# A change to a kernel

A Trainium2 kernel in Tile. Each change is traced through the code before it is run; then its result is given, and at the end why.

## The inputs

From the reference program:

~~~python
D_MODEL = 1024
BATCH = 1
SEQ = 1024
DEPTH = 1
CHUNK = 64
GMLP_BLOCK = 128
GMLP_GROUPS = 4
GMLP_GROUP_WIDTH = 128
GMLP_WIDTH = GMLP_GROUPS * GMLP_GROUP_WIDTH
MLA_HEADS = 8
QK_NOPE_DIM = 64
QK_ROPE_DIM = 32
QK_HEAD_DIM = QK_NOPE_DIM + QK_ROPE_DIM
V_HEAD_DIM = 64
Q_LORA_RANK = 256
KV_LORA_RANK = 128
MLA_WIDTH = MLA_HEADS * V_HEAD_DIM
MIX_WIDTH = GMLP_WIDTH + MLA_WIDTH
ROPE_THETA = 10000.0
Q_BLOCK = 128
IN_PROJ_OFFSETS = (512, 1024, 1280, 1408)
IN_PROJ_WIDTH = 1440
FFN_HIDDEN = 2816
RMS_EPS = 1e-6
kernel_name = "hybrid_gmlp_mla_macaron_block"
_first_inputs = setup_inputs
_narrow_inputs = setup_inputs
~~~

The reference program's inputs, by name, type and shape:

~~~text
x: float32 [1, 1024, 1024]
positions: int32 [1, 1024]
ffn1_norm: float32 [1, 1024]
ffn1_w_gate: float32 [1, 1024, 2816]
ffn1_w_up: float32 [1, 1024, 2816]
ffn1_w_down: float32 [1, 2816, 1024]
mix_norm: float32 [1, 1024]
w_in: float32 [1, 1024, 1440]
gmlp_v_norm: float32 [1, 4, 128]
gmlp_w_s: float32 [1, 4, 128, 128]
gmlp_b_s: float32 [1, 4, 128]
q_latent_norm: float32 [1, 256]
w_uq: float32 [1, 256, 768]
kv_latent_norm: float32 [1, 128]
w_ukv: float32 [1, 128, 1024]
q_head_norm: float32 [1, 96]
k_head_norm: float32 [1, 96]
gmlp_out_norm: float32 [1, 512]
mla_out_norm: float32 [1, 512]
w_out: float32 [1, 1024, 1024]
ffn2_norm: float32 [1, 1024]
ffn2_w_gate: float32 [1, 1024, 2816]
ffn2_w_up: float32 [1, 1024, 2816]
ffn2_w_down: float32 [1, 2816, 1024]
final_norm: float32 [1, 1024]
~~~

## The kernel

This version passes the check below. Parts that the changes do not touch are left out, as marked.

~~~python
# ... lines 1 to 4 stand in the diff
import concourse.tile as tile
from concourse import mybir
from concourse.masks import make_identity
F32 = mybir.dt.float32
F32R = mybir.dt.float32r
BF16 = mybir.dt.bfloat16
I32 = mybir.dt.int32
AF = mybir.ActivationFunctionType
# ... lines 13 to 16 left out
P = 128
D = 1024
KD = D // P
S = 1024
NT = S // P
FH = 2816
NF = FH // P
GW = 512
H = 8
DN, DR, DV = 64, 32, 64
DQ = DN + DR
QL, KL = 256, 128
LAT = QL + KL + DR
LATS = ((0, QL), (QL, QL + KL), (QL + KL, LAT))
EPS = 1e-6
QSCALE = float(np.float32(DQ) ** np.float32(-0.5))
# ... lines 33 to 36 left out
def pieces(value, bits, count):
    out = []
    for _ in range(count):
# ... lines 40 to 49 left out
        out.append(float(p))
        value -= p
    return out
def f(ap):
    return ap.bitcast(F32)
class View:
    __slots__ = ("buf",)
    def __init__(self, buf):
        self.buf = buf
    def __getitem__(self, index):
# ... lines 60 to 62 left out
    rearrange = bitcast = unsqueeze = to_broadcast = _same
class Recorder:
    def __init__(self, dry, step):
        self.dry, self.step = dry, step
    def __getattr__(self, name):
        def issue(*args, **kwargs):
            d = self.dry
# ... lines 70 to 76 stand in the diff
        self.clock, self.bufs = 0.0, {"sb": [], "ps": []}
        self.vector = self.scalar = self.gpsimd = self.sync = Recorder(self, 0.01)
        self.tensor = Recorder(self, 1.0)
    def take(self, space, shape, name, dt=F32):
        b = [int(np.prod(shape[1:])), self.clock, self.clock, name]
        self.bufs[space].append(b)
        return View(b)
    def const(self, shape, name, dt=F32):
        return View(None)
# ... lines 86 to 105 stand in the diff
    done = np.zeros(len(size), bool)
    for i in order:
        near = np.flatnonzero(done & (first <= last[i] + reach[i]) & (last >= first[i] - reach[i]))
        room = np.full(blocks, reach[i])
        for j in near:
            gap = max(first[i] - last[j], first[j] - last[i])
            s = room[at[j]:at[j] + size[j]]
            np.minimum(s, gap if gap > 0 else -1.0, out=s)
        w = np.lib.stride_tricks.sliding_window_view(room, size[i]).min(axis=1)
        best = w.max()
        if best <= 0:
            return at, i
        at[i] = np.flatnonzero(w == best)[0]
        done[i] = True
    return at, None
class Real:
# ... lines 122 to 128 stand in the diff
        self.drams = ctx.enter_context(tc.tile_pool(name="dram", bufs=1, space=DRAM))
        self.consts = ctx.enter_context(tc.tile_pool(name="cp", bufs=1))
        self.smalls = ctx.enter_context(tc.tile_pool(name="sp", bufs=6))
        pool = ctx.enter_context(tc.tile_pool(name="sb", bufs=1))
        self.floats, self.ring, self.end, self.gaps = floats, pool.ring(4 * floats), 0, 0
        self.banks = psum.tile([P, 8 * 512], F32, name="psum")
    def skip(self, floats):
        if floats > 0:
            self.gaps += 1
            self.ring.tile([P, floats], F32, name=f"gap{self.gaps}")
    def take(self, space, shape, name, dt=F32):
        i = self.made[space]
        self.made[space] += 1
        size = int(np.prod(shape[1:]))
        assert self.sizes[space][i] == size
        if space == "ps":
            o = self.at[space][i] * 512
            return self.banks[:, o:o + size * 512]
        o = self.at[space][i] * GRAIN
        if o < self.end:
            self.skip(self.floats - self.end)
            self.end = 0
        self.skip(o - self.end)
        self.end = o + -(-size // 8) * 8
        return self.ring.tile(shape, dt, name=name)
    def const(self, shape, name, dt=F32):
        return self.consts.tile(shape, dt, name=name)
    def small(self, shape, name):
        return self.smalls.tile(shape, F32, tag=f"s{shape[1]}", name=name)
    def dram(self, shape, name):
# ... lines 159 to 164 stand in the diff
        dry = Dry()
        block(dry, *args)
        block(Real(ctx, tc, dry, FLOATS), *args)
def block(nc, x, positions, ffn1_norm, ffn1_w_gate, ffn1_w_up,
          ffn1_w_down, mix_norm, w_in, gmlp_v_norm, gmlp_w_s, gmlp_b_s, q_latent_norm, w_uq,
          kv_latent_norm, w_ukv, q_head_norm, k_head_norm, gmlp_out_norm, mla_out_norm, w_out,
          ffn2_norm, ffn2_w_gate, ffn2_w_up, ffn2_w_down, final_norm, out):
    mm = nc.tensor.matmul
    x = x[0]
    out = out[0]
    def tile_(shape, name, dt=F32):
        return nc.take("sb", shape, name, dt)
    def big(name):
        return nc.take("ps", [P, 2], name)
    def bank(name):
        return nc.take("ps", [P, 1], name)
    def small(name, w=1):
        return nc.small([P, w], name)
    ident = nc.const([P, P], "ident")
    nc.identity(ident)
    fold = nc.const([P, 64], "fold")
# ... lines 186 to 196 stand in the diff
        r = small(f"r_{name}", w)
        nc.gpsimd.tensor_tensor(r, ms, mhalf[:, 0:w], op=ALU.pow)
        return r
    def rsqrt_table(ms, name, w, r=None):
        r = small(f"r_{name}", w) if r is None else r
        t = small(f"t_{name}", w)
        nc.scalar.activation(r, ms, AF.Sqrt)
# ... lines 204 to 206 left out
        nc.vector.scalar_tensor_tensor(r, t, 1.5, r, op0=ALU.add, op1=ALU.mult)
        return r
    def row_rstd(src, junk, name, count):
        ss = small(f"ss_{name}")
        nc.scalar.activation(junk, src, AF.Square, accum_out=ss)
        return rsqrt_mean(ss, name, 1, count)
    def split(src, hi, lo):
        nc.scalar.copy(hi, src)
        nc.vector.tensor_tensor(lo, src, f(hi), op=ALU.subtract)
    def split_scaled(src, scale, hi, lo):
        nc.scalar.activation(hi, src, AF.Copy, scale=scale)
        nc.vector.scalar_tensor_tensor(lo, src, scale, f(hi), op0=ALU.mult, op1=ALU.subtract)
    def transposed(src, name):
        halves = [bank(f"tp{i}_{name}") for i in range(2)]
        for k in range(KD):
            nc.tensor.transpose(halves[k // 4][:, (k % 4) * P:(k % 4 + 1) * P], src[:, k * P:(k + 1) * P], ident)
# ... lines 223 to 226 left out
    def rows(t):
        return slice(t * P, (t + 1) * P)
    def load(dst, src):
        nc.sync.dma_start(dst, src)
        return dst
    def q_split(src, shape, name):
        hi, lo = tile_(shape, f"{name}_h", F32R), tile_(shape, f"{name}_l", F32R)
        split(src, hi, lo)
        return hi, lo
    steps = []
    class Step:
# ... lines 238 to 241 left out
        def before(self, lead, fn, floor=0):
            self.pre.append((max(self.index - lead, floor), fn))
            return self
        def do(self, fn):
            self.works.append(fn)
            return self
    def run_steps():
        agenda = {}
        for st in steps:
            for i, fn in st.pre:
                agenda.setdefault(i, []).append(fn)
        for st in steps:
            for fn in agenda.get(st.index, ()):
                fn()
            for fn in st.works:
                fn()
    NU = NF // 2
    HALVES = ((0, 2), (2, 4))
    class XOps:
        def __init__(self, name):
            self.nm, self.b, self.ops = name, {}, {}
        def tile(self, i, xt, g):
            xn = tile_([P, D], f"xn{i}_{self.nm}")
            normed(xt, g, xn, f"{self.nm}{i}")
            hv = transposed(xn, f"{self.nm}{i}")
            n, c = i // 4, (i % 4) * P
            for k in range(2):
                if i % 4 == 0:
                    self.b[k, n] = tile_([P, 4, 512], f"b{k}{n}_{self.nm}")
                nc.scalar.copy(self.b[k, n][:, :, c:c + P], hv[k])
# ... lines 272 to 277 stand in the diff
            hi, lo = self.ops[key]
# ... lines 279 to 299 stand in the diff
    FIRST = ("P1", "P2", "P5")
    QUARTERS = {"A11": (0, 0), "A21": (0, 1), "A12": (1, 0), "A22": (1, 1)}
    ORDER_H = ("A11", "A12", "S4", "A22", "S1", "S2", "S3")
    LEAD_LOAD, LEAD_SUM, LEAD_SPLIT = 9, 3, 2
    class GateUp:
        def __init__(self, tag, xo, wg, wu, hd):
            self.tag, self.xo, self.hd = tag, xo, hd
            self.wv = [w.rearrange("(k p) f -> p k f", p=P) for w in (wg, wu)]
            self.raw, self.s, self.ops, self.pairs, self.ev, self.h = {}, {}, {}, {}, {}, {}
        def load(self, u, k):
            r = tile_([P, 8, 256], f"raw{k}_{self.tag}{u}")
            for m in range(2):
                load(r[:, 4 * m:4 * m + 4, :], self.wv[m][:, 4 * k:4 * k + 4, u * 256:(u + 1) * 256])
            self.raw[u, k] = r
        def value(self, u, key):
            if key[0] == "S":
                return self.s[u, key]
            k, j = QUARTERS[key]
            return self.raw[u, k][:, :, j * P:(j + 1) * P]
        def sum(self, u, d, x0, x1, op):
            t = self.s[u, d] = tile_([P, 8, P], f"{d}_{self.tag}{u}")
            nc.vector.tensor_tensor(t, self.value(u, x0), self.value(u, x1), op=op)
        def sums(self, u, which):
            if which == 0:
                self.sum(u, "S1", "A21", "A22", ALU.add)
                self.sum(u, "S2", "S1", "A11", ALU.subtract)
            else:
                self.sum(u, "S4", "A12", "S2", ALU.subtract)
                self.sum(u, "S3", "A11", "A21", ALU.subtract)
        def split(self, u, key):
            v = self.value(u, key)
            hi = tile_([P, 8, P], f"{key}h_{self.tag}{u}", F32R)
            lo = tile_([P, 8, P], f"{key}l_{self.tag}{u}", F32R)
            nc.scalar.copy(hi, v)
            nc.vector.tensor_tensor(lo, v, f(hi), op=ALU.subtract)
            self.ops[u, key] = hi, lo
        def product(self, u, pn, ka, kb, pair):
            nm = f"{self.tag}{u}"
# ... lines 338 to 341 left out
            for m in range(2):
                o = bk[:, m * 512:(m + 1) * 512]
                n = 0
                for k in range(4):
                    for lhs, rhs in ((wh, xh), (wh, xl), (wl, xh)):
                        mm(o, lhs[:, 4 * m + k, :], rhs[:, k, :], start=pn in FIRST and n == 0, stop=n == 11,
# ... lines 348 to 350 left out
            if pn in ("P1", "P6", "P5"):
                ev[u, pn] = tile_([P, D], f"{pn}_{nm}")
                nc.scalar.copy(ev[u, pn], bk)
                return
            hk = {"P2": "A11", "P7": "A22", "P3": "A21", "P4": "A12"}[pn]
            h[u, hk] = tile_([P, 512], f"h{hk}_{nm}")
            if pn == "P4":
                sg = tile_([P, 512], f"sg_{nm}")
                nc.scalar.activation(sg, bk[:, 0:512], AF.Silu)
                nc.vector.tensor_tensor(h[u, hk], bk[:, 512:D], sg, op=ALU.mult)
            else:
                c = ev[u, {"P2": "P1", "P7": "P5", "P3": "P6"}[pn]]
                nc.vector.tensor_tensor(c, bk, c, op=ALU.add)
                nc.scalar.activation(c[:, 0:512], c[:, 0:512], AF.Silu)
                nc.vector.tensor_tensor(h[u, hk], c[:, 0:512], c[:, 512:D], op=ALU.mult)
            if pn == "P3":
                self.hsum(u, "S1", "A21", "A22", ALU.add)
                self.hsum(u, "S2", "S1", "A11", ALU.subtract)
                self.hsum(u, "S3", "A11", "A21", ALU.subtract)
            if pn == "P4":
                self.hsum(u, "S4", "A12", "S2", ALU.subtract)
            for key in {"P2": ("A11",), "P7": ("A22",), "P3": ("S1", "S2", "S3"), "P4": ("A12", "S4")}[pn]:
                r = (ORDER_H.index(key) * NU + u) * P
                nc.sync.dma_start(self.hd[r:r + P, :], h[u, key])
# ... lines 375 to 388 stand in the diff
                st.before(LEAD_SPLIT, lambda u=u, ka=ka: self.split(u, ka), floor)
            return at
    EARLY = [(0, BY_NAME["P1"]), (0, BY_NAME["P2"]), (1, BY_NAME["P1"]), (1, BY_NAME["P2"])]
    GU_ORDER = EARLY + [(u, p) for u in range(NU) for p in PRODUCTS if (u, p) not in EARLY]
    DOWN = (("P3", "S4", "B22", "B"), ("P1", "A11", "B11", "A"), ("P2", "A12", "B21", "B"), ("P6", "S2", "T2", "A"),
            ("P5", "S1", "T1", "B"), ("P7", "S3", "T3", "A"), ("P4", "A22", "T4", "A"))
    DOWN_FIRST = ("P3", "P1", "P2", "P5")
    CHUNKS = ((0, 2), (2, 2), (4, 2), (6, 2), (8, 2), (10, 1))
    BLOCKS = {"B11": (0, 0), "B12": (0, 1), "B21": (1, 0), "B22": (1, 1)}
# ... lines 398 to 401 left out
    class Down:
# ... lines 403 to 406 left out
        def load_w(self, key, ci):
            (k, n), (u0, nu) = BLOCKS[key], CHUNKS[ci]
            t = self.b[key, ci] = tile_([P, nu, 512], f"w{key}_{self.tag}{ci}")
            load(t, self.wdv[:, u0:u0 + nu, k, n * 512:(n + 1) * 512])
        def load_h(self, key, ci):
            u0, nu = CHUNKS[ci]
            r = (ORDER_H.index(key) * NU + u0) * P
            t = self.a[key, ci] = tile_([P, nu, 512], f"a{key}_{self.tag}{ci}")
            load(t, self.hd[r:r + nu * P, :].rearrange("(u p) t -> p u t", p=P))
# ... lines 416 to 419 left out
        def sums_early(self, ci):
            b, nu = self.b, CHUNKS[ci][1]
            t3 = b["T3", ci] = tile_([P, nu, 512], f"T3_{self.tag}{ci}")
            nc.vector.tensor_tensor(t3, b["B22", ci], b["B12", ci], op=ALU.subtract)
            t1 = b["T1", ci] = b["B12", ci]
            nc.vector.tensor_tensor(t1, t1, b["B11", ci], op=ALU.subtract)
        def sums_late(self, ci):
            b, nu = self.b, CHUNKS[ci][1]
            t2 = b["T2", ci] = tile_([P, nu, 512], f"T2_{self.tag}{ci}")
            nc.vector.tensor_tensor(t2, b["B22", ci], b["T1", ci], op=ALU.subtract)
            t4 = b["T4", ci] = b["B21", ci]
            nc.vector.tensor_tensor(t4, t4, t2, op=ALU.subtract)
        def split_l(self, key, ci):
            v = self.a.pop((key, ci))
            hi = tile_([P, CHUNKS[ci][1], 512], f"a{key}h_{self.tag}{ci}", F32R)
            lo = tile_([P, CHUNKS[ci][1], 512], f"a{key}l_{self.tag}{ci}", F32R)
# ... lines 436 to 438 left out
        def split_r(self, key, ci):
            v = self.b[key, ci]
            shape = [P, CHUNKS[ci][1], 512]
            hi = tile_(shape, f"w{key}h_{self.tag}{ci}", F32R)
            lo = tile_(shape, f"w{key}l_{self.tag}{ci}", F32R)
# ... lines 444 to 446 left out
        def product(self, pn, ka, kb, group, ci):
# ... lines 448 to 450 left out
            last = pn == "P4"
# ... lines 452 to 457 left out
            for c, j, t in work:
                (hh, hl), (dh, dl) = self.l[ka, c], self.r[kb, c]
                tl = rows(t)
# ... lines 461 to 478 left out
        def steps(self):
            made = {}
            for pn, ka, kb, group in DOWN:
                for ci in range(6):
                    st = made[pn, ci] = Step(lambda a=(pn, ka, kb, group, ci): self.product(*a))
                    st.before(LEAD_H, lambda ka=ka, ci=ci: self.load_h(ka, ci))
                    if pn in ("P3", "P1", "P2"):
                        st.before(LEAD_WD, lambda kb=kb, ci=ci: self.load_w(kb, ci))
                    if pn == "P2":
                        st.before(4, lambda ci=ci: self.load_w("B12", ci))
                        st.do(lambda ci=ci: self.sums_early(ci))
                    if pn == "P6":
                        st.before(2, lambda ci=ci: self.sums_late(ci))
                    st.before(LEAD_DS, lambda ka=ka, kb=kb, ci=ci: (self.split_l(ka, ci), self.split_r(kb, ci)))
            made["P3", 2].do(lambda: self.load_x(0))
            made["P6", 0].do(lambda: self.load_x(1))
            return made
    x1d = nc.dram([S, D], "x1d")
    x2d = nc.dram([S, D], "x2d")
    yAd = nc.dram([S, GW], "yAd")
    hds = [nc.dram([7 * NU * P, 512], f"hd{i}") for i in range(2)]
    pos = nc.const([P, NT], "pos", I32)
    bT = nc.const([P, 4], "bT")
    cossin = nc.const([P, 2, NT, 16], "cossin")
    glat = nc.const([P, 3], "glat")
    gqcol = nc.const([P, 1], "gqcol")
    gkcol = nc.const([P, 1], "gkcol")
    def row_tile(src, name):
        return load(tile_([P, D], name), src)
    xo1 = XOps("f1")
# ... lines 509 to 525 stand in the diff
        nc.sync.dma_start(glat[:, 0:2], q_latent_norm[0].rearrange("(k p) -> p k", p=P))
        nc.sync.dma_start(glat[:, 2:3], kv_latent_norm[0].unsqueeze(1))
        nc.gpsimd.memset(gqcol, QSCALE)
        nc.gpsimd.memset(gkcol, 1.0)
        graw = small("graw", 2)
        nc.sync.dma_start(graw[0:DN, 0:1], q_head_norm[0][0:DN].unsqueeze(1))
        nc.sync.dma_start(graw[0:DN, 1:2], k_head_norm[0][0:DN].unsqueeze(1))
        nc.gpsimd.tensor_scalar(gqcol[0:DN], graw[0:DN, 0:1], QSCALE, None, op0=ALU.mult)
        nc.gpsimd.tensor_copy(gkcol[0:DN], graw[0:DN, 1:2])
        if True:
            inv = tile_([P, 16], "inv")
            for i, v in enumerate(INV_FREQ):
                nc.gpsimd.memset(inv[:, i:i + 1], v)
            posf = tile_([P, NT], "posf")
            nc.gpsimd.tensor_copy(posf, pos)
            a = tile_([P, NT, 16], "ang")
            nc.gpsimd.tensor_tensor(a, posf.unsqueeze(2).to_broadcast([P, NT, 16]),
                                    inv.unsqueeze(1).to_broadcast([P, NT, 16]), op=ALU.mult)
            k = tile_([P, NT, 16], "kk")
            for mult, bits, count in ((4096, 7, 8), (1, 12, 4)):
                period = TWO_PI * mult
                nc.vector.tensor_scalar(k, a, float(1 / period), MAGIC, op0=ALU.mult, op1=ALU.add)
                nc.vector.tensor_scalar(k, k, MAGIC, None, op0=ALU.subtract)
                for piece in pieces(period, bits, count):
                    nc.vector.scalar_tensor_tensor(a, k, -piece, a, op0=ALU.mult, op1=ALU.add)
            both = tile_([P, 2, NT, 16], "both")
            nc.vector.tensor_scalar(both[:, 1], a, PI_F, -PI_F, op0=ALU.min, op1=ALU.max)
            nc.vector.scalar_tensor_tensor(k, both[:, 1], -1.0, both[:, 1], op0=ALU.mult, op1=ALU.max)
            nc.vector.tensor_scalar(both[:, 0], k, -1.0, float(np.float32(np.pi / 2)), op0=ALU.mult, op1=ALU.add)
# ... lines 555 to 561 stand in the diff
    wiv = w_in[0].rearrange("(k p) c -> p k c", p=P)
    def load_in(key, j, c0, width):
        mx[key, "raw", j] = load(tile_([P, 4, width], f"raw_{key}{j}"), wiv[:, 4 * j:4 * j + 4, c0:c0 + width])
    def split_in(key, k, width):
        raw = mx[key, "raw", k // 2]
        mx[key].append(q_split(raw[:, 2 * (k % 2):2 * (k % 2) + 2, :], [P, 2, width], f"{key}{k}"))
    def project(ps, xm, ws):
        h, l = xm
        for k in range(KD):
            wh, wl = ws[k // 2]
            wh, wl = wh[:, k % 2, :], wl[:, k % 2, :]
            mm(ps, h[:, k, :], wh, start=k == 0, stop=False)
            mm(ps, h[:, k, :], wl, start=False, stop=False)
            mm(ps, l[:, k, :], wh, start=False, stop=k == KD - 1)
    def mix_gain():
        mx["gm"] = row_tile(mix_norm[0].partition_broadcast(P), "gmix")
    def mix_norm_tile(t):
# ... lines 579 to 584 left out
        for k in range(2):
            split(hv[k], xmh[:, 4 * k:4 * k + 4, :], xml[:, 4 * k:4 * k + 4, :])
# ... lines 587 to 590 left out
        ps = bank(f"vps{t}")
# ... lines 592 to 601 left out
        nc.vector.tensor_tensor(v3, v3, r.unsqueeze(2).to_broadcast([P, 4, P]), op=ALU.mult)
# ... lines 603 to 606 left out
        mx["at"] = [tile_([P, 4, LAT], f"at{i}") for i in range(2)]
# ... lines 608 to 610 left out
    def latent_in(t):
        ps = bank(f"aps{t}")
        project(ps[:, 0:LAT], mx["xm"][t], mx["wa"])
        at, ssl, rl = mx["at"][t // 4][:, t % 4, :], mx["ssl"][:, t], mx["rl"][:, t]
        nc.scalar.copy(at, ps[:, 0:LAT])
        jk = tile_([P, LAT], f"jk{t}")
        for i, (c0, c1) in enumerate(LATS):
            nc.scalar.activation(jk[:, c0:c1], at[:, c0:c1], AF.Square, accum_out=ssl[:, i:i + 1])
        ms = small(f"ms_c{t}", 2)
        for i, (c0, c1) in enumerate(LATS[0:2]):
# ... lines 621 to 636 left out
        nc.gpsimd.tensor_tensor(ta, src, cc, op=ALU.mult)
# ... lines 638 to 660 left out
    def key_rope(p):
        rr = tile_([P, 2, 2, DR], f"krt{p}")
        ts, kt = slice(2 * p, 2 * p + 2), mx["kt"]
        src = mx["at"][p // 2][:, 2 * (p % 2):2 * (p % 2) + 2, QL + KL:LAT]
# ... lines 665 to 674 left out
    def split_kv():
        raw = mx["raw_kv"]
        mx["wkv"] = [tile_([P, D], f"wkv_{n}", F32R) for n in "hl"]
        split_scaled(raw, glat[:, 2:3], *mx["wkv"])
    def out_gain():
        mx["goA"] = load(tile_([P, GW], "goA"), gmlp_out_norm[0].partition_broadcast(P))
    def u_tile(t):
        if t % 2 == 0:
            mx["u"][t // 2] = tile_([P, 2, GW], f"u{t // 2}")
        ps = bank(f"ups{t}")
        project(ps, mx["xm"][t], mx["wu"])
        nc.scalar.activation(mx["u"][t // 2][:, t % 2, :], ps, AF.Gelu_apprx_tanh)
    def mix_pair(p):
        (vh, vl), ws = mx["v"][p], mx["ws"]
        ps = big(f"mix{p}").rearrange("p (g t c) -> p g t c", g=4, t=2)
        for g in range(4):
            gs = slice(g * P, (g + 1) * P)
            mm(ps[:, g], ws[0][:, gs], vh[:, :, gs], start=True, stop=False)
            mm(ps[:, g], ws[0][:, gs], vl[:, :, gs], start=False, stop=False)
            mm(ps[:, g], ws[1][:, gs], vh[:, :, gs], start=False, stop=True)
        mx["mix", p] = ps
    def gmlp_pair(p):
        u, ps = mx["u"][p], mx.pop(("mix", p))
        for g in range(4):
            gs = slice(g * P, (g + 1) * P)
            nc.vector.scalar_tensor_tensor(u[:, :, gs], ps[:, g], bT[:, g:g + 1], u[:, :, gs],
                                           op0=ALU.add, op1=ALU.mult)
        for j in range(2):
            t = 2 * p + j
# ... lines 704 to 710 stand in the diff
        for k in range(3):
            nc.tensor.transpose(cps[:, k * P:(k + 1) * P], at[:, k * P:(k + 1) * P], ident)
        chl = tile_([P, 2, 3 * P], f"chl{t}", F32R)
        ch, cl = chl[:, 0], chl[:, 1]
        split(cps[:, 0:3 * P], ch, cl)
        mx["chl", t] = chl
    def latent_tile(t):
        chl, wuq, wkv = mx.pop(("chl", t)), mx["wuq"], mx["wkv"]
        ch, cl = chl[:, 0], chl[:, 1]
        qps = big(f"qps{t}").rearrange("p (a b) -> p a b", a=2)[:, :, 0:4 * DQ]
        for a in range(2):
            cs = slice(a * 4 * DQ, (a + 1) * 4 * DQ)
            for k in range(2):
                ks = slice(k * P, (k + 1) * P)
                mm(qps[:, a, :], ch[:, ks], wuq[k][0][:, cs], start=k == 0, stop=False)
                mm(qps[:, a, :], ch[:, ks], wuq[k][1][:, cs], start=False, stop=False)
                mm(qps[:, a, :], cl[:, ks], wuq[k][0][:, cs], start=False, stop=k == 1)
        kps = big(f"kps{t}")
        ks = slice(2 * P, 3 * P)
        for a in range(2):
            cs = slice(a * 512, (a + 1) * 512)
            mm(kps[:, cs], ch[:, ks], wkv[0][:, cs], start=True, stop=False)
# ... lines 733 to 740 stand in the diff
        ssq = small(f"ssq{t}", 16)
        rl = mx["rl"][:, t]
        split_scaled(kvh[:, :, DN:], rl[:, 1:2], v_t[:, :, 0:DV], v_t[:, :, DV:])
        nc.scalar.copy(k_t[:, :, 0:DN], kvh[:, :, 0:DN])
        nc.scalar.copy(q4, qps4)
        sk = tile_([P, H, DN], f"sk{t}")
        nc.scalar.activation(sk, k_t[:, :, 0:DN], AF.Square)
        nc.vector.tensor_reduce(ssq[:, 8:16], sk, axis=AX.X, op=ALU.add)
        for a in range(2):
            sq = tile_([P, 4, DQ], f"sq{t}_{a}")
            nc.scalar.activation(sq, q4[:, a], AF.Square)
            nc.vector.tensor_reduce(ssq[:, 4 * a:4 * a + 4], sq, axis=AX.X, op=ALU.add)
        nc.vector.tensor_scalar(ssq[:, 0:8], ssq[:, 0:8], rl[:, 2:3], EPS, op0=ALU.mult, op1=ALU.add)
        nc.vector.tensor_scalar(ssq[:, 8:16], ssq[:, 8:16], rl[:, 3:4], mx["ssl"][:, t, 2:3], op0=ALU.mult, op1=ALU.add)
        rr = rsqrt_table(ssq, f"qk{t}", 16)
        rs = small(f"rs_{t}", 16)
        for i in range(2):
            nc.vector.tensor_scalar(rs[:, 8 * i:8 * i + 8], rr[:, 8 * i:8 * i + 8], rl[:, i:i + 1], None, op0=ALU.mult)
        nc.vector.tensor_tensor(q_t, q_t, rs[:, 0:8].unsqueeze(2).to_broadcast([P, H, DQ]), op=ALU.mult)
        nc.vector.tensor_tensor(k_t[:, :, 0:DN], k_t[:, :, 0:DN], rs[:, 8:16].unsqueeze(2).to_broadcast([P, H, DN]),
                                op=ALU.mult)
        nc.gpsimd.tensor_tensor(k_t[:, :, DN:DQ], mx["krr"][:, t:t + 1, :].to_broadcast([P, H, DR]),
                                rr[:, 8:16].unsqueeze(2).to_broadcast([P, H, DR]), op=ALU.mult)
# ... lines 764 to 775 stand in the diff
    for t in range(4):
        steps[v0 - 5 + t].do(lambda t=t: mix_norm_tile(t))
    for t in range(4, NT):
        vs[t].before(4, lambda t=t: mix_norm_tile(t), v0)
# ... lines 780 to 787 stand in the diff
    vs[0].before(3, v_gain)
    sm["u0"].before(3, spatial_weights)
    sm["u1"].before(0, out_gain)
    sm["a0"].before(6, load_uq)
    sm["a0"].before(4, latent_setup)
    sm["a0"].before(4, load_kv)
    sm["a0"].before(1, split_uq)
    sm["a0"].before(1, split_kv)
    sm["a0"].before(0, rope_tables)
# ... lines 797 to 814 stand in the diff
        tl = slice(t * P, n)
        ps = bank(f"s{h}_{t}") if n <= 512 else big(f"s{h}_{t}")
# ... lines 817 to 827 stand in the diff
        nc.scalar.activation(pr[:, 0:n], ps[:, 0:n], AF.Exp, bias=nm, accum_out=mx["sum", h, t // 2][:, t % 2:t % 2 + 1])
        mx["p", h, t] = pr
    def score_pair(h, pi):
        mx["sum", h, pi] = small(f"rs{h}_{pi}", 2)
        for j in range(2):
            scores(h, 2 * pi + j)
    def transposed_p(h, pi):
# ... lines 835 to 837 left out
        for gi, (c0, c1) in enumerate(groups):
            ps = bank(f"pt{h}_{pi}_{c0}")
            hi = tile_([P, 512], f"ph{h}_{pi}_{c0}", F32R)
            lo = tile_([P, 512], f"pl{h}_{pi}_{c0}", F32R)
            o = 0
            if c0 > c1:
                nc.gpsimd.memset(f(hi[:, 0:P]), 0.0)
                nc.gpsimd.memset(f(lo[:, 0:P]), 0.0)
                o = P
            for i, (c, j) in enumerate(((c0, 0), (c0, 1), (c1, 0), (c1, 1))):
                if i * P >= o:
                    nc.tensor.transpose(ps[:, i * P:(i + 1) * P], prs[j][:, c * P:(c + 1) * P], ident)
            split(ps[:, o:], hi[:, o:], lo[:, o:])
            pts += [(c0, hi[:, 0:256], lo[:, 0:256]), (c1, hi[:, 256:512], lo[:, 256:512])]
# ... lines 852 to 855 left out
        for i, (c, hi, lo) in enumerate(pts):
# ... lines 857 to 861 left out
    def folded(h, pi):
# ... lines 863 to 869 left out
        nc.vector.tensor_tensor(mx["yB"][t // 4][:, t % 4:t % 4 + 2, h, :], yps[:, 0:2 * DV].rearrange("p (t d) -> p t d", t=2),
                                rinv.unsqueeze(2).to_broadcast([P, 2, DV]), op=ALU.mult)
    items = [(h, pi) for ps in ((0, 1), (2, 3)) for h in range(2) for pi in ps]
    items += [(h, pi) for h in range(2, H) for pi in range(NT // 2)]
# ... lines 874 to 876 left out
    att = {}
    for n in range(len(items) + D2):
        st = att[n] = Step()
        if n == 0:
            st.do(lambda: head_T(0, 0))
            st.do(lambda: head_T(1, 0))
        if n == 3:
            st.do(lambda: head_T(0, 1))
            st.do(lambda: head_T(1, 1))
        for op in ORDER:
            if op == "F" and D2 <= n:
                st.do(lambda i=items[n - D2]: folded(*i))
            if op == "P" and D1 <= n < len(items) + D1:
                st.do(lambda i=items[n - D1]: transposed_p(*i))
            if n < len(items):
                h, pi = items[n]
                if op == "S":
                    st.do(lambda h=h, pi=pi: score_pair(h, pi))
                if op == "T" and 0 < h < H - 1 and pi in TP:
                    st.do(lambda h=h, pi=pi: head_T(h + 1, pi - TP[0]))
            if op == "W" and D1 <= n < len(items) + D1:
                st.do(lambda i=items[n - D1]: weighted(*i))
    wov = w_out[0].rearrange("(k p) e -> p k e", p=P)
    wo = {}
    last = len(items) - 1
    def load_out(k):
        hi = tile_([P, D], f"woh{k}", F32R)
        lo = tile_([P, D], f"wol{k}", F32R)
        for e in range(2):
            es = slice(e * 512, (e + 1) * 512)
            raw = load(tile_([P, 512], f"raw_wo{k}_{e}"), wov[:, k, es])
            nc.scalar.copy(hi[:, es], raw)
            nc.gpsimd.tensor_tensor(lo[:, es], raw, f(hi[:, es]), op=ALU.subtract)
        wo[k] = (hi, lo)
    for k in range(KD):
        att[last - 3 + k // 2].before(0, lambda k=k: load_out(k))
    def out_gain_b():
        mx["goB"] = load(tile_([P, GW], "goB"), mla_out_norm[0].partition_broadcast(P))
    att[last].do(out_gain_b)
    def y_tile(t):
        y = tile_([P, D], f"y{t}")
        load(y[:, 0:GW], yAd[rows(t), :])
        ysrc = mx["yB"][t // 4][:, t % 4].rearrange("p h d -> p (h d)")
        r = row_rstd(ysrc, y[:, GW:], f"yb{t}", GW)
        nc.vector.scalar_tensor_tensor(y[:, GW:], ysrc, r, mx["goB"], op0=ALU.mult, op1=ALU.mult)
# ... lines 922 to 924 left out
        for k in range(2):
            split(hv[k], yh[:, 4 * k:4 * k + 4, :], yl[:, 4 * k:4 * k + 4, :])
        mx["y", t] = (yh, yl)
    xo2 = XOps("f2")
    def out_tile(t):
        x2 = row_tile(x1d[rows(t), :], f"x2_{t}")
        yh, yl = mx["y", t]
        pe = [bank(f"wo{t}_{e}") for e in range(2)]
        for k in range(KD):
            wh, wl = wo[k]
            for e in range(2):
                es = slice(e * 512, (e + 1) * 512)
                mm(pe[e], yh[:, k, :], wh[:, es], start=k == 0, stop=False)
                mm(pe[e], yh[:, k, :], wl[:, es], start=False, stop=False)
            for e in range(2):
                mm(pe[e], yl[:, k, :], wh[:, e * 512:(e + 1) * 512], start=False, stop=k == KD - 1)
# ... lines 941 to 947 stand in the diff
    att[last + 1].do(lambda: y_tile(0))
    att[last + 2].do(lambda: y_tile(1))
    ws_ = {t: Step(lambda t=t: out_tile(t)) for t in range(NT)}
    for t in range(2, NT):
# ... lines 952 to 965 stand in the diff
        nc.vector.tensor_tensor(mx["of", t][:, es], x3[:, es], mx["gf"][:, es], op=ALU.mult)
    def tail2(t, x3):
        mx["of", t] = tile_([P, D], f"o{t}")
        mx["ssf", t] = tile_([P, 2], f"ssf{t}")
        half_square(t, 1, x3)
    def finish2(t, x3):
        if t < 4:
# ... lines 973 to 977 left out
        nc.vector.tensor_tensor(tot, ss[:, 0:1], ss[:, 1:2], op=ALU.add)
        r = rsqrt_mean(tot, f"fin{t}", 1, D)
        nc.vector.tensor_scalar(o[:, 0:512], o[:, 0:512], r, None, op0=ALU.mult)
        nc.sync.dma_start(out[rows(t), 0:512], o[:, 0:512])
        nc.scalar.activation(o[:, 512:D], o[:, 512:D], AF.Copy, scale=r)
        nc.scalar.dma_start(out[rows(t), 512:D], o[:, 512:D])
    Down("b", hds[1], ffn2_w_down[0], x2d, finish2, tail2).steps()
# ... lines 985 to 989 left out
_OUTS = [((1, S, D), "float32")]
def kernel(**inputs):
    import concourse.bacc as bacc
# ... lines 993 to 995 left out
    for name in _INS:
        a = np.ascontiguousarray(inputs[name])
        arrays[f"in_{name}"] = a
        args.append(nc.dram_tensor(f"in_{name}", a.shape, mybir.dt.from_np(a.dtype), kind="ExternalInput").ap())
    for i, (shape, dtype) in enumerate(_OUTS):
        args.append(nc.dram_tensor(f"out_{i}", shape, mybir.dt.from_np(np.dtype(dtype)), kind="ExternalOutput").ap())
# ... lines 1002 to 1005 left out
~~~

## The check

Each version is built for the chip and then run in the instruction-level simulator with its race detector on. The run must end, and the outputs must be finite and agree with the reference within bounds. A version can fail by a data race, a semaphore race, a deadlock, NaN or inf, wrong values, a read of memory that it has not written, or a refusal by the build. The simulator fills memory that was never written with NaN and refuses most reads of bytes that still belong to an earlier tile. Tile gives a tile its slot at its first write; tiles of one tag take their slots in the order in which the code first writes them, while other ready work may be reordered; a deadlock over slots is found when the kernel is built. The race detector takes semaphore waits and drains, with what follows from them, as order. Queue order serves between TensorE's matmuls and transposes, except in the row-tile case below; on another engine it does not order a compute instruction's write after an earlier compute instruction's read, whatever the distance. It also counts as data races, when nothing orders them, two engines on one PSUM bank and 32-partition quadrant, reads included; two matmuls from different row tiles of one tiling mode into one bank and quadrant; and two Pool instructions in which different Q7 cores both read or both write the same 16 partitions, the cores being counted from each operand's start partition. A wait on an engine's compute instruction covers its earlier compute instructions. Most reads of SBUF or PSUM bytes last written under another tensor's name are refused, padding included.

## Change 1, to the kernel above

~~~diff
--- before.py
+++ after.py
@@ -1,4 +1,4 @@
-from contextlib import ExitStack
+from contextlib import ExitStack, nullcontext
 from fractions import Fraction
 import numpy as np
 import concourse.bass as bass
@@ -70,7 +70,7 @@
             d.clock += self.step
             for v in (*args, *kwargs.values()):
                 if isinstance(v, View) and v.buf is not None:
-                    v.buf[2] = d.clock
+                    v.buf[2] = max(v.buf[2], d.clock + (HOLD if name == "dma_start" else 0.0))
         return issue
 class Dry:
     def __init__(self):
@@ -86,20 +86,25 @@
     small = dram = const
     def identity(self, ap):
         pass
+    def after(self, *instructions):
+        return nullcontext()
+HOLD = 24.0
 GRAIN = 128
 REACH = 160.0
-def place(bufs, blocks, grain):
+def place(bufs, blocks, grain, in_time=False):
     n = len(bufs)
     size = [-(-b[0] // grain) for b in bufs]
     first = np.array([b[1] for b in bufs])
     last = np.array([b[2] for b in bufs])
-    reach = np.full(n, REACH)
-    order = sorted(range(n), key=lambda i: (-size[i] * (last[i] - first[i] + 30.0), i))
-    for _ in range(60):
+    reach = np.full(n, 1e9 if in_time else REACH)
+    weight = np.array(size) * (last - first + 30.0)
+    for _ in range(150):
+        order = sorted(range(n), key=lambda i: (first[i] if in_time else -weight[i], i))
         at, left = placed(order, size, first, last, reach, blocks)
         if left is None:
             return at.tolist()
         reach[(first <= last[left]) & (last >= first[left])] *= 0.6
+        weight[left] *= 1.5
     raise MemoryError(f"no room for {bufs[left]}")
 def placed(order, size, first, last, reach, blocks):
     at = np.full(len(size), -1)
@@ -122,7 +127,8 @@
     def __init__(self, ctx, tc, dry, floats):
         nc = self.nc = tc.nc
         self.vector, self.scalar, self.gpsimd, self.sync, self.tensor = nc.vector, nc.scalar, nc.gpsimd, nc.sync, nc.tensor
-        self.at = {"sb": place(dry.bufs["sb"], floats // GRAIN, GRAIN), "ps": place(dry.bufs["ps"], 8, 1)}
+        self.at = {"sb": place(dry.bufs["sb"], floats // GRAIN, GRAIN), "ps": place(dry.bufs["ps"], 8, 1, True)}
+        self.tc = tc
         self.sizes = {k: [b[0] for b in v] for k, v in dry.bufs.items()}
         self.made = {"sb": 0, "ps": 0}
         psum = ctx.enter_context(tc.tile_pool(name="psum", bufs=1, space=PSUM))
@@ -159,6 +165,11 @@
         return self.drams.tile(shape, F32, name=name)
     def identity(self, ap):
         make_identity(self.nc, ap)
+    def after(self, *instructions):
+        stack = ExitStack()
+        for i in instructions:
+            stack.enter_context(self.tc.issue_after(i.ins))
+        return stack
 FLOATS = 51 * 1024 - 512
 def tile_block(tc, *args):
     with ExitStack() as ctx:
@@ -186,11 +197,11 @@
     nc.vector.tensor_tensor(fold, ident[:, 0:64], ident[:, 64:128], op=ALU.add)
     mhalf = nc.const([P, 16], "mhalf")
     nc.gpsimd.memset(mhalf, -0.5)
-    mrow = nc.const([1, P], "mrow", BF16)
-    nc.gpsimd.memset(mrow, 0.0)
-    nc.gpsimd.memset(mrow[:, 0:64], 1.0)
-    mneg = nc.const([1, 64], "mneg", BF16)
-    nc.gpsimd.memset(mneg, -1e30)
+    spare = P - DQ
+    qmark, kmark = (nc.const([P, NT * spare], n) for n in ("qmark", "kmark"))
+    for mark, half, v in ((qmark, slice(0, 64), 1.0), (kmark, slice(64, P), -1e30)):
+        nc.gpsimd.memset(mark, 0.0)
+        nc.gpsimd.memset(mark[half, 0:(NT - 1) * (spare + 1) + 1:spare + 1], v)
     def rsqrt_mean(ss, name, w, count):
         ms = small(f"ms_{name}", w)
         nc.vector.tensor_scalar(ms, ss, 1.0 / count, EPS, op0=ALU.mult, op1=ALU.add)
@@ -272,6 +283,19 @@
             if i == 3:
                 self.split("B11", self.b[0, 0])
                 self.split("B21", self.b[1, 0])
+            if i >= 4:
+                self.second(i, slice(c, c + P))
+        def second(self, i, cs):
+            b11, b12, b21, b22 = (v[:, :, cs] for v in (self.b[0, 0], self.b[0, 1], self.b[1, 0], self.b[1, 1]))
+            if i == 4:
+                self.t3 = tile_([P, 4, 512], f"t3_{self.nm}")
+                self.ops["T2"] = [tile_([P, 4, 512], f"xT2{n}_{self.nm}", F32R) for n in "hl"]
+            t3, hi, lo = (v[:, :, cs] for v in (self.t3, *self.ops["T2"]))
+            t2 = tile_([P, 4, P], f"t2{i}_{self.nm}")
+            nc.vector.tensor_tensor(t3, b22, b12, op=ALU.subtract)
+            nc.vector.tensor_tensor(t2, t3, b11, op=ALU.add)
+            self.last = (nc.scalar.copy(hi, t2), nc.vector.tensor_tensor(lo, t2, f(hi), op=ALU.subtract))
+            nc.vector.tensor_tensor(b21, b21, t2, op=ALU.subtract)
         def split(self, key, src, parts=HALVES):
             if key not in self.ops:
                 self.ops[key] = [tile_([P, 4, 512], f"x{key}{n}_{self.nm}", F32R) for n in "hl"]
@@ -279,21 +303,17 @@
             for a, b in parts:
                 nc.scalar.copy(hi[:, a:b], src[:, a:b])
                 nc.vector.tensor_tensor(lo[:, a:b], src[:, a:b], f(hi[:, a:b]), op=ALU.subtract)
-        def sums(self):
-            b11, b12, b21, b22 = self.b[0, 0], self.b[0, 1], self.b[1, 0], self.b[1, 1]
-            t3 = tile_([P, 4, 512], f"t3_{self.nm}")
-            t2 = tile_([P, 4, 512], f"t2_{self.nm}")
-            for a, b in HALVES:
-                nc.vector.tensor_tensor(t3[:, a:b], b22[:, a:b], b12[:, a:b], op=ALU.subtract)
-                nc.vector.tensor_tensor(t2[:, a:b], t3[:, a:b], b11[:, a:b], op=ALU.add)
-                nc.vector.tensor_tensor(b21[:, a:b], b21[:, a:b], t2[:, a:b], op=ALU.subtract)
-                self.split("T2", t2, ((a, b),))
-            for a, b in HALVES:
-                nc.vector.tensor_tensor(b12[:, a:b], b12[:, a:b], b11[:, a:b], op=ALU.subtract)
-                self.split("T1", b12, ((a, b),))
-            self.split("T3", t3)
-            self.split("B22", b22)
-            self.split("T4", b21)
+        def rest(self, key):
+            with nc.after(*self.last):
+                self.rest_of(key)
+        def rest_of(self, key):
+            b11, b12 = self.b[0, 0], self.b[0, 1]
+            if key == "T1":
+                for a, b in HALVES:
+                    nc.vector.tensor_tensor(b12[:, a:b], b12[:, a:b], b11[:, a:b], op=ALU.subtract)
+                    self.split("T1", b12, ((a, b),))
+            else:
+                self.split(key, {"T3": self.t3, "B22": self.b[1, 1], "T4": self.b[1, 0]}[key])
     PRODUCTS = (("P1", "A11", "B11", "a"), ("P2", "A12", "B21", "b"), ("P6", "S2", "T2", "a"), ("P5", "S1", "T1", "c"),
                 ("P7", "S3", "T3", "a"), ("P3", "S4", "B22", "c"), ("P4", "A22", "T4", "a"))
     BY_NAME = {p[0]: p for p in PRODUCTS}
@@ -375,14 +395,15 @@
         def hsum(self, u, d, x0, x1, op):
             t = self.h[u, d] = tile_([P, 512], f"h{d}_{self.tag}{u}")
             nc.vector.tensor_tensor(t, self.h[u, x0], self.h[u, x1], op=op)
-        def steps(self, order, floor=0, loaded=()):
+        def steps(self, order, floor=0, loaded=(), load_at=()):
             at = {}
             for u, (pn, ka, kb, pair) in order:
                 st = at[u, pn] = Step(lambda u=u, a=(pn, ka, kb, pair): self.product(u, *a))
                 if pn == "P1":
                     for k in range(2):
                         if (u, k) not in loaded:
-                            st.before(LEAD_LOAD - k, lambda u=u, k=k: self.load(u, k))
+                            lead = st.index - load_at[u] if u < len(load_at) else LEAD_LOAD - k
+                            st.before(lead, lambda u=u, k=k: self.load(u, k))
                 if pn == "P6":
                     for which in range(2):
                         st.before(LEAD_SUM - which, lambda u=u, w=which: self.sums(u, w), floor)
@@ -509,17 +530,19 @@
     gu1 = GateUp("a", xo1, ffn1_w_gate[0], ffn1_w_up[0], hds[0])
     xts = [row_tile(x[rows(0), :], "xa0")]
     g1 = row_tile(ffn1_norm[0].partition_broadcast(P), "g1")
-    xts.append(row_tile(x[rows(1), :], "xa1"))
-    gu1.load(0, 0)
-    xts += [row_tile(x[rows(t), :], f"xa{t}") for t in (2, 3)]
-    gu1.load(0, 1)
+    xts += [row_tile(x[rows(t), :], f"xa{t}") for t in (1, 2, 3)]
+    for k in range(2):
+        gu1.load(0, k)
     xts += [row_tile(x[rows(t), :], f"xa{t}") for t in range(4, NT)]
     for t in range(4):
         xo1.tile(t, xts[t], g1)
     made = gu1.steps(GU_ORDER, loaded=((0, 0), (0, 1)))
     for i, j in ((4, 0), (5, 0), (6, 1), (7, 1)):
         steps[j].do(lambda i=i: xo1.tile(i, xts[i], g1))
-    steps[2].do(xo1.sums)
+    def rest(xo, at):
+        for key, j in (("T1", 2), ("T3", 3), ("B22", 3), ("T4", 4)):
+            steps[at + j].do(lambda key=key: xo.rest(key))
+    rest(xo1, 0)
     def rope_angles():
         nc.sync.dma_start(pos, positions[0].rearrange("(t p) -> p t", p=P))
         nc.sync.dma_start(bT, gmlp_b_s[0].rearrange("g p -> p g"))
@@ -555,7 +578,7 @@
             nc.scalar.activation(cossin, both, AF.Sin)
     made[2, "P1"].do(rope_angles)
     def finish1(t, x1):
-        nc.sync.dma_start(x1d[rows(t), :], x1)
+        nc.gpsimd.dma_start(x1d[rows(t), :], x1)
         mx["x", t] = x1
     down1 = Down("a", hds[0], ffn1_w_down[0], x, finish1).steps()
     mx = {"wv": [], "wa": [], "wu": [], "wuq": [], "v": [], "xm": {}, "u": {}, "q": {}, "k": {}, "vv": {}}
@@ -704,7 +727,7 @@
             ya = tile_([P, GW], f"ya{t}")
             r = row_rstd(u[:, j, :], ya, f"ya{t}", GW)
             nc.vector.scalar_tensor_tensor(ya, u[:, j, :], r, mx["goA"], op0=ALU.mult, op1=ALU.mult)
-            nc.sync.dma_start(yAd[rows(t), :], ya)
+            nc.gpsimd.dma_start(yAd[rows(t), :], ya)
     def latent_T(t):
         at = mx["at"][t // 4][:, t % 4, :]
         cps = bank(f"cps{t}")
@@ -733,8 +756,12 @@
             mm(kps[:, cs], ch[:, ks], wkv[1][:, cs], start=False, stop=False)
             mm(kps[:, cs], cl[:, ks], wkv[0][:, cs], start=False, stop=True)
         kvh = kps.rearrange("p (h c) -> p h c", h=H)
-        q_t = tile_([P, H, P], f"qn{t}", F32)[:, :, 0:DQ]
-        k_t = tile_([P, H, P], f"kn{t}", F32)[:, :, 0:DQ]
+        q_all = tile_([P, H, P], f"qn{t}")
+        k_all = tile_([P, H, P], f"kn{t}")
+        q_t, k_t = q_all[:, :, 0:DQ], k_all[:, :, 0:DQ]
+        for a, mark in ((q_all, qmark), (k_all, kmark)):
+            m = mark[:, t * spare:(t + 1) * spare].unsqueeze(1)
+            nc.gpsimd.tensor_copy(a[:, :, DQ:P], m.to_broadcast([P, H, spare]))
         v_t = tile_([P, H, 2 * DV], f"vv{t}", F32R)
         q4 = q_t.rearrange("p (a h) c -> p a h c", a=2)
         qps4 = qps.rearrange("p a (h c) -> p a h c", h=4)
@@ -764,12 +791,12 @@
         tab = tile_([P, 2, H, DR], f"rt{t}")
         rope(q_t[:, :, DN:DQ], q_t[:, :, DN:DQ], mx["ccq"][:, t:t + 1, :].to_broadcast([P, H, DR]),
              mx["snq"][:, t:t + 1, :].to_broadcast([P, H, DR]), tab[:, 0], tab[:, 1])
-        mx["q"][t], mx["k"][t], mx["vv"][t] = q_t, k_t, v_t
+        mx["q"][t], mx["k"][t], mx["vv"][t] = q_all, k_all, v_t
     vs = [Step(lambda t=t: v_tile(t)) for t in range(NT)]
     sm = {}
     works = {"u": u_tile, "m": mix_pair, "g": gmlp_pair, "a": latent_in, "k": key_rope, "c": latent_T, "l": latent_tile}
-    for ch in ("u0 u1 m0 g0 u2 u3 m1 g1 u4 u5 m2 g2 u6 u7 m3 g3 a0 c0 a1 k0 l0 c1 a2 l1 c2 a3 k1 l2 c3 a4 l3 c4 a5 k2 l4 "
-               "c5 a6 c6 a7 c7 k3 l5 l6 l7").split():
+    for ch in ("u0 u1 m0 g0 u2 u3 m1 g1 a0 c0 a1 k0 l0 u4 c1 a2 l1 c2 a3 k1 l2 u5 m2 c3 a4 l3 g2 c4 a5 k2 l4 u6 "
+               "c5 a6 c6 l5 a7 c7 k3 l6 u7 m3 l7").split():
         sm[ch] = Step(lambda f=works[ch[0]], n=int(ch[1]): f(n))
     v0 = vs[0].index
     vs[0].before(12, mix_gain)
@@ -780,8 +807,8 @@
     for j in range(2):
         vs[0].before(8 - j, lambda j=j: load_in("wv", j, GW, GW))
         sm["u0"].before(7 - j, lambda j=j: load_in("wu", j, 0, GW))
-        sm["a0"].before(13 - j, lambda j=j: load_in("wa", j, 2 * GW, LAT))
-    for k, (lv, lu, la) in enumerate(((4, 5, 10), (3, 5, 9), (2, 4, 8), (1, 3, 7))):
+        sm["a0"].before(9 - j, lambda j=j: load_in("wa", j, 2 * GW, LAT))
+    for k, (lv, lu, la) in enumerate(((4, 5, 7), (3, 5, 6), (2, 4, 5), (1, 3, 4))):
         vs[0].before(lv, lambda k=k: split_in("wv", k, GW))
         sm["u0"].before(lu, lambda k=k: split_in("wu", k, GW))
         sm["a0"].before(la, lambda k=k: split_in("wa", k, LAT))
@@ -797,18 +824,18 @@
     sm["l7"].do(lambda: mx.__setitem__("yB", [tile_([P, 4, H, DV], f"yB{i}") for i in range(2)]))
     def head_T(h, half):
         if half == 0:
-            mx["qk", h] = [tile_([DQ, S], f"{n}{h}", F32R) for n in ("qh", "ql", "kh", "kl")]
+            mx["qk", h] = [tile_([P, S], f"{n}{h}", F32R) for n in ("qh", "ql", "kh", "kl")]
         tiles = mx["qk", h]
         ps = big(f"T{h}_{half}")
         cs = slice(half * 512, (half + 1) * 512)
         for i, (src, col) in enumerate(((mx["q"], gqcol), (mx["k"], gkcol))):
             for t in range(4):
-                nc.tensor.transpose(ps[0:DQ, i * 512 + t * P:i * 512 + (t + 1) * P], src[4 * half + t][:, h, :], ident)
+                nc.tensor.transpose(ps[:, i * 512 + t * P:i * 512 + (t + 1) * P], src[4 * half + t][:, h, :], ident)
         for i, col in enumerate((gqcol, gkcol)):
             hi, lo = tiles[2 * i], tiles[2 * i + 1]
-            pv = ps[0:DQ, i * 512:(i + 1) * 512]
-            nc.scalar.activation(hi[:, cs], pv, AF.Copy, scale=col[0:DQ])
-            nc.vector.scalar_tensor_tensor(lo[:, cs], pv, col[0:DQ], f(hi[:, cs]), op0=ALU.mult, op1=ALU.subtract)
+            pv = ps[:, i * 512:(i + 1) * 512]
+            nc.scalar.activation(hi[:, cs], pv, AF.Copy, scale=col)
+            nc.vector.scalar_tensor_tensor(lo[:, cs], pv, col, f(hi[:, cs]), op0=ALU.mult, op1=ALU.subtract)
     def scores(h, t):
         qh, ql, kh, kl = mx["qk", h]
         n = (t + 1) * P
@@ -817,11 +844,9 @@
         for c0 in range(0, n, 512):
             c1 = min(max(n, c0 + 256), c0 + 512)
             cs = slice(c0, c1)
-            last = n <= c0 + 512
             mm(ps[:, cs], qh[:, tl], kh[:, cs], start=True, stop=False)
             mm(ps[:, cs], qh[:, tl], kl[:, cs], start=False, stop=False)
-            mm(ps[:, cs], ql[:, tl], kh[:, cs], start=False, stop=not last)
-        mm(ps[:, n - 64:n], mrow, mneg, start=False, stop=True)
+            mm(ps[:, cs], ql[:, tl], kh[:, cs], start=False, stop=True)
         nm = small(f"nm{h}_{t}")
         nc.vector.tensor_reduce(nm, ps[:, 0:n], axis=AX.X, op=ALU.max, negate=True)
         pr = tile_([P, n], f"p{h}_{t}")
@@ -941,7 +966,7 @@
         for e in range(2):
             es = slice(e * 512, (e + 1) * 512)
             nc.vector.tensor_tensor(x2[:, es], pe[e], x2[:, es], op=ALU.add)
-        nc.sync.dma_start(x2d[rows(t), :], x2)
+        nc.gpsimd.dma_start(x2d[rows(t), :], x2)
         if t == 0:
             mx["g2"] = row_tile(ffn2_norm[0].partition_broadcast(P), "g2")
         xo2.tile(t, x2, mx["g2"])
@@ -952,14 +977,14 @@
         ws_[t].before(2, lambda t=t: y_tile(t), ws_[0].index)
     base2 = len(steps)
     gu2 = GateUp("b", xo2, ffn2_w_gate[0], ffn2_w_up[0], hds[1])
-    gu2.steps(GU_ORDER)
-    steps[base2 + 1].do(xo2.sums)
+    gu2.steps(GU_ORDER, base2, load_at=(base2 - 1, base2))
+    rest(xo2, base2)
     def normalized(t, x3):
         if t == 0:
             mx["gf"] = row_tile(final_norm[0].partition_broadcast(P), "gf")
         o = tile_([P, D], f"o{t}")
         normed(x3, mx["gf"], o, f"fin{t}")
-        nc.sync.dma_start(out[rows(t), :], o)
+        nc.gpsimd.dma_start(out[rows(t), :], o)
     def half_square(t, e, x3):
         es = slice(e * 512, (e + 1) * 512)
         nc.scalar.activation(tile_([P, 512], f"jf{t}{e}"), x3[:, es], AF.Square, accum_out=mx["ssf", t][:, e:e + 1])
~~~

### Trace

1. The diff, in its order.
 - `Recorder` extends a DMA operand's life by `HOLD = 24.0`. `place` gets `in_time`, 150 rounds and growing weights; PSUM placement uses time order.
 - `after` wraps `issue_after`.
 - `mrow` and `mneg` go; `qmark` and `kmark` [128, 256] come, filled on Pool.
 - `XOps.sums` becomes per-tile `second` plus `rest`.
 - `GateUp.steps` gets `load_at`. Several stores move from sync to gpsimd.
 - `latent_tile` fills columns 96..127 of q and k. `head_T` uses 128 partitions, and `scores` loses its mask matmul.
 - The `sm` step list is reordered, the `wa` leads shrink, and `gu2` starts with a floor of `base2`.

2. Mask arithmetic: does the mark put -1e30 on the right scores? `spare` is 32, and the slice `0:232:33` names columns 0, 33, ..., 231. For tile t, column 33t is offset t inside `t * 32:(t + 1) * 32`. For t=0 that is offset 0, for t=3 column 99 at offset 3, for t=7 column 231 at offset 7. A query row below 64 holds 1 and a key row from 64 up holds -1e30 at that offset. Their product is non-zero only for equal tiles, which are the old `n - 64:n` columns. `gqcol` is QSCALE and `gkcol` is 1.0 on partitions 96..127, so the term is about -1e29 and finite. The mask holds.

3. Who writes columns 96..127 before `transpose(..., src[...][:, h, :], ident)` reads them? `nc.gpsimd.tensor_copy(a[:, :, DQ:P], ...)` writes [128, 8, 32] for both arrays, SBUF to SBUF, and the saved object is `q_all` or `k_all`. The normalising operations touch 0:96 only. The transposes fill partitions 0..127 of the two banks, and the copies read the same ranges. This closes.

4. Pool partitions: `memset(mark[64:128, ...])` starts at partition 64, so its core 0 writes partitions 64..79, where core 4 wrote in the full memset. The Trainium skill's GPSIMD engine page says consecutive Pool instructions do not order the cores. The two writes overlap in one tile, so Tile records a WAW dependency. Whether it becomes a wait on the same engine is not printed, so this remains a possible race only.

5. `XOps.second`: tile 4 makes `self.b[k, 1]` before the call, and `t3` and T2 hi/lo are made at i=4. Slices are c=0, 128, 256, 384 for i=4..7. t3 = b22-b12, t2 = t3+b11 and b21 becomes b21-t2, as before. B21 was split at i=3, before b21 changes. T1 overwrites b12 in `rest` at step 2, after tile 7 at step 1. Uses are T2 at step 4, T1 at 5, T3 at 6, B22 at 7 and T4 at 8; their splits come at or before step 4. `self.last` belongs to tile 7 by then, an earlier instruction, so its edges point forward and make no cycle.

6. `gu2.steps(GU_ORDER, base2, load_at=(base2 - 1, base2))`: for u=0 both loads fall at base2-1 and the split at base2. For u=1, P1 has index base2+2; its loads are registered at base2 before its split at base2. A middle unit uses leads 9 and 8 as before. No value is taken before its load.

7. Space: constants grow by 2048 bytes for the marks and lose 256 + 128. Known constants in bytes: 512 + 256 + 64 + 1024 + 1024 + 32 + 32 + 1024 + 3 × 32 = 4064. The ring takes 51712 × 4 = 206848. Against about 212,800 that leaves about 5,950 - 4064, about 1,900, for `smalls`. Widths 1, 2 and 16 take 192 + 192 + 384 = 768; other widths are partly left out. No overflow is shown. The placement search itself cannot be totalled by hand.

8. New `sm` list, prerequisites of latents: a0, c0, a1, k0, l0; then c1, a2, l1, c2, a3, k1, l2; then c3, a4, l3; then c4, a5, k2, l4; then c5, a6, c6, l5, a7, c7, k3, l6 and finally l7. Every l has its c and its pair's k. Weight loads at a0-9 and a0-8 precede splits at a0-7..a0-4. This part closes.

9. Does the same list keep every u, m and g? u0..u7 are present: u0 u1 u2 u3, then u4, u5, u6, u7. The m entries are m0, m1, m2, m3. The g entries are g0, g1, g2. The old list ended its group with `u6 u7 m3 g3`; the new one ends `u7 m3 l7`. g3 is absent.

10. Could g3 run elsewhere? `gmlp_pair` is reached through `works["g"]` for names in the list. The printed `.do` and `.before` lines after it name no g step. An unchanged hidden second call would already have popped `("mix", 3)` twice in the passing code. So `gmlp_pair(3)` does not run.

11. Consequence: `gmlp_pair(p)` stores `yAd[rows(t), :]` for t = 2p+j. With p = 0, 1, 2 that writes rows 0..767. Rows 768..1023 have no writer. `y_tile(t)` still runs for t=6 and t=7, through `ws_`, and does `load(y[:, 0:GW], yAd[rows(t), :])`. That reads DRAM bytes nothing wrote, filled with NaN. They would enter y, the transposes and output rows 768..1023.

12. Stores moved to gpsimd are plain DMAs, legal there, and Tile gives them waits through their tiles. They do not alter the finding.

13. Weighing: the Pool overlap of step 4 is possible only. The missing g3 is certain on every schedule, since tiles 6 and 7 load unwritten `yAd` rows. The forecast is a read of never-written memory; its NaN would follow in the output if the read were let through.

Verdict before the run: it reads memory that it has not written, or goes out of bounds (chance of passing: 4 in 100).

### Result

The version produced NaN or inf.

~~~text
NonfiniteError: yAd_88 has 65536 nan elements, 100%
~~~

## Trying a fix

Steps 9 to 11 found this fault. The 65536 elements of `yAd_88` are one load of 128 rows by 512 columns, all NaN, as for tile 6 or 7. A repair must run `gmlp_pair(3)` after `m3` and before those loads; restoring `g3` right after `m3` does so.

~~~diff
--- before.py
+++ after.py
@@ -797,5 +797,5 @@
     works = {"u": u_tile, "m": mix_pair, "g": gmlp_pair, "a": latent_in, "k": key_rope, "c": latent_T, "l": latent_tile}
     for ch in ("u0 u1 m0 g0 u2 u3 m1 g1 a0 c0 a1 k0 l0 u4 c1 a2 l1 c2 a3 k1 l2 u5 m2 c3 a4 l3 g2 c4 a5 k2 l4 u6 "
-               "c5 a6 c6 l5 a7 c7 k3 l6 u7 m3 l7").split():
+               "c5 a6 c6 l5 a7 c7 k3 l6 u7 m3 g3 l7").split():
         sm[ch] = Step(lambda f=works[ch[0]], n=int(ch[1]): f(n))
     v0 = vs[0].index
~~~

With `g3`, the four pairs store all 1024 rows of `yAd` before `y_tile` loads them. Placing it before `l7` ends the two banks of `mix3` before that latent tile's four. The new risk is space: `goA` and `u3` live longer, and two `ya` tiles of 512 floats are held for 24 clock units near `l7` and `yB`. The Pool overlap of step 4 also remains, but the old code's same-engine rewrites passed, so a pass is likelier. Chance of passing: 84 in 100.

The patched version passed the check.

The pass confirms that `g3` was the only fault the check met; the patched version was not run on a chip. The patch cures it and keeps the reordering. In it `g3` directly follows `m3`, as in the old list, while `m2` and `g2` now have steps between them. The forecast's "same-engine rewrites passed" bears little on step 4: the printed ones, such as `mrow[:, 0:64]`, start at partition 0, so no core changes.

## Why change 1 failed

The deciding rule is that every row that is read of a DRAM buffer of the kernel's own, such as `yAd`, needs a writer earlier in the program. It comes from the code and from the check's NaN fill. Before the change, the list's `u6 u7 m3 g3` supplied the last writer. A chip would be harmed too: by the code, the last 256 rows of the mixer's first half would be whatever HBM held.

The trace in hindsight. The forecast had the right cause. Step 9, the count of g entries, decided it, and step 11 carried it to the unwritten rows. The result shows the NaN found in `yAd` itself, ahead of the output that steps 11 and 13 followed it to. Step 10 partly argued about left-out lines, and soundly: a second `mx.pop(("mix", p))` would have failed. Step 7 left the placement search and some small widths open; the pass shows that they fit in the patched version. Step 4's possible overlap of Pool cores is in the patched version too, which differs only by the `g3` entry, and the check did not object there. The check counts such a pair as a data race unless waits or drains order it, so its pass means that it found the two memsets ordered in that build.

To carry over. When a change reorders a hand-written list of steps, count each kind of entry in the old and new lists, and for any entry lost check which rows of a DRAM buffer lose their writer while the later loads remain.
